# A change to a kernel

A Trainium2 kernel in Tile. Each change is traced through the code before it is run; then its result is given, and at the end why.

## The inputs

From the reference program:

~~~python
D_MODEL = 1024
BATCH = 1
SEQ = 512
DEPTH = 1
CHUNK = 64
D_MIX = D_MODEL
HEAD_DIM = 64
ATT_WIDTH = 3 * D_MIX // 8
ATT_HEADS = ATT_WIDTH // HEAD_DIM
ATT_PAST_CHUNKS = 8
ATT_BAND = (ATT_PAST_CHUNKS + 1) * CHUNK
REL_CLIP = 128
ML_WIDTH = 3 * D_MIX // 8
ML_HEADS = ML_WIDTH // HEAD_DIM
CONV_WIDTH = 4
GLA_WIDTH = D_MIX - ATT_WIDTH - ML_WIDTH
GLA_HEADS = 4
GLA_DV = GLA_WIDTH // GLA_HEADS
GLA_DK = GLA_DV // 2
GLA_KW = GLA_HEADS * GLA_DK
GLA_RANK = 16
GLA_TAU = 16.0
IN_SPLITS = (ATT_WIDTH, ATT_WIDTH, ATT_WIDTH, ATT_WIDTH,
             ML_WIDTH, ML_WIDTH, ML_WIDTH, ML_WIDTH, ML_HEADS, ML_HEADS, ML_WIDTH,
             GLA_KW, GLA_KW, GLA_WIDTH, GLA_RANK, GLA_WIDTH)
D_IN = sum(IN_SPLITS)
EPS = 1e-6
NEG = -1e30
MLA_HEADS = 8
QK_NOPE_DIM = 64
QK_ROPE_DIM = 32
QK_HEAD_DIM = QK_NOPE_DIM + QK_ROPE_DIM
V_HEAD_DIM = 64
Q_LORA_RANK = 256
KV_LORA_RANK = 128
ROPE_THETA = 10000.0
Q_BLOCK = 128
MLA_OUT = MLA_HEADS * V_HEAD_DIM
RWKV_HEADS = 8
def setup_inputs(seed=0):
    out = dict(first_inputs(seed))
    for name, value in second_inputs(seed + 1).items():
        if name != "x":
            out[name + "_2"] = value
    return out
def setup_inputs(seed=0):
    import zlib
    import numpy as np
    out = dict(_drawn_inputs(seed))
    spreads = {}
    factors = {'b_alpha': 2.772,
     'rel_bias': 7.004,
     'q_norm_g_2': 3.966,
     'kv_norm_g_2': 3.301,
     'mla_out_g_2': 4.472,
     'rwkv_w2_2': 8.0,
     'rwkv_a0_2': 4.002,
     'rwkv_a2_2': 4.034,
     'rwkv_k_k_2': 8.0,
     'rwkv_k_a_2': 5.991,
     'rwkv_gn_g_2': 6.605,
     'rwkv_gn_b_2': 7.302,
     'router_b_2': 3.964,
     'exp_b1_2': 8.0,
     'exp_b2_2': 6.427,
     'ln2_g_2': 2.809,
     'ln2_b_2': 2.863}
    for name, (base, spread) in spreads.items():
        noise = np.random.default_rng([zlib.crc32(name.encode()), seed]).standard_normal(out[name].shape)
        drawn = base * np.exp(spread * noise) if base else spread * noise
        out[name] = __import__('jax').numpy.asarray(drawn.astype(out[name].dtype))
    for name, factor in factors.items():
        out[name] = (out[name] * factor).astype(out[name].dtype)
    return out
~~~

## The kernel

This version passes the check below. Parts that the changes do not touch are left out, as marked.

~~~python
import numpy as np
from contextlib import ExitStack
from types import SimpleNamespace
import concourse.bass as bass
from concourse import mybir
F32 = mybir.dt.float32
F32R = mybir.dt.float32r
I32 = mybir.dt.int32
U32 = mybir.dt.uint32
U8 = mybir.dt.uint8
AF = mybir.ActivationFunctionType
OP = mybir.AluOpType
AX = mybir.AxisListType
PSUM = bass.MemoryType.PSUM
P = 128
S = 512
NT = S // P
NI = 2 * NT
D = 1024
KD = D // P
EPS = 1e-6
LN_EPS = 1e-5
GN_EPS = 64e-5
NEG = -1e30
E = 32
# ... lines 26 to 34 stand in the diff
PV = {}
_o = 0
for _n, _w in (("norm_g", 8), ("conv", 24), ("b_alpha", 1), ("bi", 1), ("bf", 1),
               ("mu", 14), ("w0", 4), ("a0", 4), ("k_k", 4), ("k_a", 4), ("r_k", 4), ("emb_g", 8), ("emb_b", 8),
               ("q_g", 2), ("kv_g", 1), ("c", 8), ("ab0", 8), ("ab1", 8), ("ab3", 8), ("ab4", 8), ("ln1_g", 8), ("ln1_b", 8)):
# ... lines 40 to 42 left out
RV = {}
_o = 0
for _n, _w in (("ml_g", 384), ("gla_g", 256), ("final_g", 1024), ("emb_g", 1024), ("emb_b", 1024),
               ("mla_g", 512), ("gn_g", 512), ("gn_b", 512), ("ln1_g", 1024), ("ln1_b", 1024), ("ln2_g", 1024),
               ("ln2_b", 1024), ("router_b", 32), ("ada_b", 6144)):
    RV[_n] = slice(_o, _o + _w)
    _o += _w
RV_N = _o
def constants():
# ... lines 52 to 58 left out
    gm.append(((t // LEVELS[-1] == u // LEVELS[-1]) & (t <= u)).astype(np.float32))
# ... lines 60 to 70 left out
    for n, sz in enumerate((16, 32)):
# ... lines 72 to 75 left out
    c["eye16"] = np.broadcast_to(np.eye(16, dtype=np.float32).reshape(1, 256), (P, 256)).copy()
# ... lines 77 to 85 left out
    c["places"] = np.broadcast_to(np.stack([np.array(PLACES), 32 * np.array(BLOCKS), np.where(e == 0, 2.0 ** 20, 0) - e]),
                                  (P, 3, E)).astype(np.float32)
    c["group"] = (i[:, None] // 32).astype(np.float32)
    c["invf"] = np.broadcast_to((10000.0 ** (-np.arange(0, 32, 2, dtype=np.float64) / 32)).astype(np.float32), (P, 16)).copy()
    return c
class K:
    def __init__(self, tc, nc, I, ctx):
        self.tc, self.nc, self.I, self.ctx = tc, nc, I, ctx
        self.uid = 0
    def pool(self, name, bufs=1, space=None, ctx=None, side=None):
        kw = {} if space is None else {"space": space}
        if side is not None:
            kw["side"] = side
        if space is not bass.MemoryType.DRAM:
            kw["reuse_waits"] = "tile"
        return (ctx or self.ctx).enter_context(self.tc.tile_pool(name=name, bufs=bufs, **kw))
    def t(self, pool, shape, dt=F32, tag=None, bufs=None):
        self.uid += 1
        kw = {}
        if tag is not None:
            kw["tag"] = tag
        if bufs is not None:
            kw["bufs"] = bufs
        return pool.tile(list(shape), dt, name=f"{tag or 't'}_{self.uid}", **kw)
    def unit(self, src, nk, n, parts=None, after=(), gain=None):
# ... lines 111 to 115 left out
        if gain is not None:
            nc.gpsimd.tensor_mul(r, r, gain)
        if parts is None:
# ... lines 119 to 121 left out
        with ExitStack() as order:
            for ins in after:
                order.enter_context(self.tc.issue_after(ins))
            nc.scalar.copy(hi, r)
            nc.vector.tensor_sub(lo, r, hi)
        return hi, lo
    def mm3(self, out, ah, al, bh, bl, first, last):
# ... lines 129 to 131 left out
        return mm(out, al, bh, start=False, stop=last)
    def rsqrt(self, out, x, n, scale, eps):
        self.nc.vector.tensor_scalar(out=out, in0=x, scalar1=scale, scalar2=eps, op0=OP.mult, op1=OP.add)
        return self.nc.gpsimd.tensor_tensor(out=out, in0=out, in1=self.mhalf[:, :n], op=OP.pow)
    def stream(self, ctx, usize, raw, hi, lo, side="right"):
# ... lines 137 to 142 left out
    nc, I = k.nc, k.I
# ... lines 144 to 157 left out
def transpose_split(k, psp, src, nk, hi, lo, scale=None, src_tag=None):
    nc = k.nc
    for kk in range(nk):
        ps = k.t(psp, [P, S], tag="ps")
        for t in range(NT):
            nc.tensor.transpose(ps[:, t * P:(t + 1) * P], src(t, kk), k.ident)
        evac_split(k, ps, hi[:, kk], lo[:, kk], None if scale is None else scale(kk))
def evac_split(k, ps, hi, lo, sc=None):
    nc = k.nc
    if sc is None:
        nc.scalar.copy(hi, ps)
        nc.vector.tensor_sub(lo, ps, hi)
    else:
        nc.scalar.activation(hi, ps, AF.Identity, scale=sc)
        nc.vector.scalar_tensor_tensor(out=lo, in0=ps, scalar=sc, in1=hi.bitcast(F32), op0=OP.mult, op1=OP.subtract)
def block1(k):
    nc, I, tc = k.nc, k.I, k.tc
    st = ExitStack()
    with st:
# ... lines 177 to 182 left out
        y = k.t(yp, [P, NT, D], tag="y")
        w = I["w_in"].rearrange("(k p) n -> p k n", p=P)
        body = ExitStack()
        with body:
# ... lines 187 to 189 left out
            with k.tc.tile_pool(name="x1", bufs=1) as xp:
                junk = k.t(xp, [P, D], tag="junk")
                x = k.t(xp, [P, NT, D], tag="x")
# ... lines 193 to 196 left out
                for t in range(NT):
                    nc.scalar.activation(junk, x[:, t], AF.Square, accum_out=ss[:, t:t + 1])
                    k.rsqrt(rs[:, t:t + 1], ss[:, t:t + 1], 1, 1.0 / D, EPS)
# ... lines 200 to 204 left out
            mod = Mod(k, k.pool("mod", 2, None, mctx, "right"), psb)
            def proj_T(c0, n, evac):
                run_all(proj_T_pieces(c0, n, evac))
            def proj_T_pieces(c0, n, evac):
# ... lines 209 to 211 left out
                for i, (uh, ul) in enumerate(us):
# ... lines 213 to 229 left out
            def proj_tok_pieces(c0, n, evac):
# ... lines 231 to 235 left out
                for i, (uh, ul) in enumerate(us):
# ... lines 237 to 260 left out
        b2 = Block2(k)
# ... lines 262 to 265 left out
        x = k.t(op, [P, NT, D], tag="xr")
        for t in range(NT):
            nc.scalar.dma_start(x[:, t], I["x"][t * P:(t + 1) * P])
        fg = bcast(k, op, "final_g", "fg")
# ... lines 270 to 286 left out
        def finish(ps, t, nh):
            ns = slice(nh * S, (nh + 1) * S)
            xt = x[:, t, ns]
# ... lines 290 to 292 left out
            nc.vector.tensor_mul(xt, xt, fg[:, ns])
            nc.vector.bn_stats(stats[t][:, nh], xt)
            if nh:
                b2.rows(t, x[:, t], stats[t], ss[:, t], ow)
# ... lines 297 to 300 left out
        for n, i in enumerate(order):
# ... lines 302 to 311 left out
        for t in range(NT):
            for i in order:
                product(pss[t], t, i, ur[i])
                if t > 1 and i == order[0]:
                    b2.inputs(t - 2, x[:, t - 2], ow, psp)
            finish(pss[t], t, 1)
        for t in (2, 3):
            b2.inputs(t, x[:, t], ow, psp)
    return b2
def silu2(k, pool, out, ps, n, tag):
    th = k.t(pool, [P, S], tag=tag)[:, :n]
    k.nc.scalar.activation(th, ps, AF.Tanh, scale=0.5)
    k.nc.vector.scalar_tensor_tensor(out=out, in0=th, scalar=1.0, in1=ps, op0=OP.add, op1=OP.mult)
def log_sigmoid(k, pool, out, x, n, rows, bias):
# ... lines 326 to 329 left out
    nc.scalar.activation(a, x, AF.Abs, bias=bias)
    nc.scalar.activation(a, a, AF.Exp, scale=-1.0)
    nc.scalar.activation(a, a, AF.Ln, bias=k.one[rows])
    nc.vector.tensor_scalar(out=m, in0=x, scalar1=bias, scalar2=0.0, op0=OP.add, op1=OP.min)
    nc.vector.tensor_sub(out, m, a)
def gla(k, proj_T, proj_tok, psp, y, ctx, more):
    nc, I = k.nc, k.I
# ... lines 337 to 345 left out
    with k.tc.tile_pool(name="glam", bufs=1) as mp:
# ... lines 347 to 488 left out
def mlstm(k, proj_T, proj_tok, psp, psb, y, mp, mw, more, step, early):
    nc, I = k.nc, k.I
    gctx = ExitStack()
    tp = k.pool("mlt", 1, None, gctx)
    gate = k.t(mp, [P, NT, 38], tag="gate")
    nc.gpsimd.memset(gate, 0.0)
    A = y[:, :, 384:768]
# ... lines 496 to 530 left out
    uT = k.t(mp, [P, NT, 38], tag="uT")
# ... lines 532 to 589 left out
    norm = head_norm(k, mw, num[:, :, :, 0:64], rden.rearrange("p t h -> p (t h)"), A, A, 6, gg)
# ... lines 591 to 597 left out
def attention_inputs(k, a, proj_T_pieces, proj_tok_pieces, ap):
    nc, I = k.nc, k.I
    qk = a.qk = k.t(ap, [P, 6, S], tag="qk")
    v = a.v = k.t(ap, [P, NT, 384], tag="v")
    bias = a.bias = k.t(ap, [P, 6, S], tag="bias")
# ... lines 603 to 617 left out
def attention(k, a, psp, y, aw, step):
    nc = k.nc
    qk, v, bias = a.qk, a.v, a.bias
# ... lines 621 to 638 left out
        st = SimpleNamespace()
# ... lines 640 to 652 left out
    ps = k.t(psp, [P, S], tag="ps")
# ... lines 654 to 697 left out
def bcast(k, pool, name, tag, n=None, off=0, bufs=None, eng=None):
    sl = RV[name]
    n = n or sl.stop - sl.start
    t = k.t(pool, [P, n], tag=tag, bufs=bufs)
    (eng or k.nc.scalar).dma_start(t, k.I["rv"][0:1, sl.start + off:sl.start + off + n].to_broadcast([P, n]))
    return t
# ... lines 704 to 712 left out
    nc, I = k.nc, k.I
# ... lines 714 to 736 left out
        nc.scalar.activation(k.cosn, n, AF.Sin, scale=-1.0, bias=half)
# ... lines 738 to 741 left out
        ps = k.t(psp, [P, S], tag="ps")
# ... lines 743 to 745 left out
class Mod:
# ... lines 747 to 751 left out
        nc.scalar.activation(self.act, c, AF.Tanh, scale=0.5)
# ... lines 753 to 764 left out
        v, kk = divmod(n, KD)
        self.raw.append(k.t(self.pool, [P, D], tag="mraw"))
# ... lines 767 to 780 left out
    def piece(self, v, kk):
# ... lines 782 to 792 left out
        ps = k.t(self.psp, [P, S], tag="ps")
# ... lines 794 to 799 left out
        if v == 5:
            sc, sh = k.modc[:, 2], k.modc[:, 3]
            nc.vector.scalar_tensor_tensor(out=sc, in0=self.cols[:, 2], scalar=1.0, in1=k.pv[:, PV["ab4"]], op0=OP.add, op1=OP.add)
            nc.vector.tensor_mul(sh, sc, k.pv[:, PV["ln1_b"]])
            nc.vector.tensor_mul(sc, sc, k.pv[:, PV["ln1_g"]])
# ... lines 805 to 808 left out
            rows = k.t(self.pool, [P, D], tag="mraw")[:32, :P]
            nc.vector.tensor_copy(rows, ps[:32, :P])
            nc.sync.dma_start(k.modd.rearrange("v (k p) -> (v k) p", p=P), rows)
MR = {n: i for i, n in enumerate(("gt1", "sh2", "sc2", "gt2", "ln1_g", "ln1_b", "emb_g", "emb_b"))}
def mod_rows(k, pool):
# ... lines 814 to 817 left out
    row = lambda sl: k.I["rv"][0, sl].rearrange("(p c) -> p c", p=P)
# ... lines 819 to 825 left out
    sc, sh, g, t = m[:, MR["sc2"]], m[:, MR["sh2"]], m[:, MR["ln1_g"]], b[:, 0]
    nc.vector.tensor_mul(t, m[:, MR["ln1_b"]], sc)
# ... lines 828 to 831 left out
def mod_row(k, pool, name, tag, lo=0, n=D, bufs=None, eng=None):
    t = k.t(pool, [P, n], tag=tag, bufs=bufs)
    v = MR[name]
    (eng or k.nc.scalar).dma_start(t, k.modr[v:v + 1, lo:lo + n].to_broadcast([P, n]))
    return t
def layer_stats(k, pool, x, eps):
    nc = k.nc
    st = k.t(pool, [P, 2, 6], tag="ln_st")
    for j in range(2):
        nc.vector.bn_stats(st[:, j], x[:, j * S:(j + 1) * S])
    mv = k.t(pool, [P, 2], tag="ln_mv")
# ... lines 843 to 849 left out
class Block2:
# ... lines 851 to 860 left out
    def rows(self, t, x, stats, ss, pool):
        k = self.k
        nc = k.nc
        mv = k.t(pool, [P, 2], tag="mv")
# ... lines 865 to 871 left out
        nc.scalar.activation(x, x, AF.Identity, scale=mv[:, 1:2], bias=e[:, 1:2])
        nc.sync.dma_start(self.xd[t * P:(t + 1) * P], x)
    def inputs(self, t, x, pool, psp):
        k = self.k
        nc = k.nc
        if t == 0:
            sc = self.sc = k.t(pool, [P, KD], tag="sc", bufs=1)
            sh = self.sh = k.t(pool, [P, KD], tag="sh", bufs=1)
            nc.vector.scalar_tensor_tensor(out=sc, in0=k.modc[:, 1], scalar=1.0, in1=k.pv[:, PV["emb_g"]], op0=OP.add, op1=OP.mult)
            nc.vector.scalar_tensor_tensor(out=sh, in0=k.modc[:, 1], scalar=1.0, in1=k.pv[:, PV["emb_b"]], op0=OP.add, op1=OP.mult)
            nc.vector.tensor_add(sh, sh, k.modc[:, 0])
        ts = slice(t * P, (t + 1) * P)
        for i in range(2):
            ks = slice(i * 4, i * 4 + 4)
            ps = k.t(psp, [P, S], tag="ps")
            for j in range(4):
                nc.tensor.transpose(ps[:, j * P:(j + 1) * P], x[:, (i * 4 + j) * P:(i * 4 + j + 1) * P], k.ident)
            p3 = ps.rearrange("p (a n) -> p a n", a=4)
            h = k.t(pool, [P, 4, P], tag="hT")
            if i:
                for j in range(4):
                    kk = i * 4 + j
                    nc.scalar.activation(h[:, j], p3[:, j], AF.Identity, scale=self.sc[:, kk:kk + 1], bias=self.sh[:, kk:kk + 1])
            else:
                b3 = lambda a: a[:, ks].unsqueeze(2).to_broadcast([P, 4, P])
                nc.vector.tensor_mul(h, p3, b3(self.sc))
                nc.vector.tensor_add(h, h, b3(self.sh))
            nc.scalar.copy(self.hh[:, ks, ts], h)
            nc.vector.tensor_sub(self.hl[:, ks, ts], h, self.hh[:, ks, ts])
# ... lines 901 to 945 left out
    def residual(self, ctx):
# ... lines 947 to 949 left out
        for nh in range(2):
            ns = slice(nh * S, (nh + 1) * S)
# ... lines 952 to 997 left out
        nc, I = k.nc, k.I
# ... lines 999 to 1033 left out
        k.nc.scalar.activation(out, ps, AF.Identity, scale=self.c["om"][:, f:f + 1])
        k.nc.vector.scalar_tensor_tensor(out=out[:, 1:], in0=ps[:, :S - 1], scalar=k.pv[:, PV["mu"]][:, f:f + 1],
                                         in1=out[:, 1:], op0=OP.mult, op1=OP.add)
    def lora(self):
# ... lines 1038 to 1047 left out
        sh = c["shift"] = k.t(self.rt, [P, 2], tag="shift", bufs=1)
# ... lines 1049 to 1054 left out
        pw, pg, pk = self.proj_T(416 + 1536, 416 + 1664, 416 + 512)
# ... lines 1056 to 1058 left out
        nc.scalar.activation(self.gd, self.gd, AF.Tanh, scale=0.5)
        nc.vector.tensor_scalar(out=self.gd, in0=self.gd, scalar1=0.5, scalar2=0.5, op0=OP.mult, op1=OP.add)
        return pk
    def feature(self, f, km, rm):
# ... lines 1063 to 1067 left out
        T = lambda tag: k.t(rt, [P, S], tag=tag, bufs=1)
        v3 = lambda a: a.rearrange("p (t n) -> p t n", t=NT)
        sq = T("sq")
        nc.scalar.activation(sq, km, AF.Square, scale=k.pv[:, PV["k_k"]][:, f:f + 1])
# ... lines 1072 to 1076 left out
        pw = ps_of()
        nc.tensor.matmul(pw, c["wa2"][0:64, fs], self.wa[0:64], start=True, stop=True)
        th = T("th")
        nc.scalar.activation(th, pw, AF.Tanh, scale=0.5, bias=c["half"][:, f:f + 1])
# ... lines 1081 to 1083 left out
        nc.scalar.activation(ta, pa, AF.Tanh, scale=0.5, bias=c["half"][:, 4 + f:5 + f])
# ... lines 1085 to 1095 left out
        nc.scalar.activation(pd, cs, AF.Exp, scale=-CC, bias=c["shift"][:, 0:1])
# ... lines 1097 to 1121 left out
        kk = T("kh")
# ... lines 1123 to 1132 left out
        ps = k.t(self.psp, [P, S], tag="ps")
# ... lines 1134 to 1177 left out
    def invert(self, f):
# ... lines 1179 to 1183 left out
        T = lambda t: slice(t * P, (t + 1) * P)
# ... lines 1185 to 1225 left out
        py = ps_of()
# ... lines 1227 to 1230 left out
    def chain(self, f):
# ... lines 1232 to 1238 left out
        T = lambda t: slice(t * P, (t + 1) * P)
# ... lines 1240 to 1245 left out
        for t in range(NT):
            mo = k.t(mp, [P, 2, 3, P], tag="mo")
# ... lines 1248 to 1252 left out
            if t % 2 == 0:
                A, B = self.gates(f, t)
            if t < NT - 1:
# ... lines 1256 to 1259 left out
                nc.scalar.copy(kt, ps[:, :2 * P].rearrange("p (a n) -> p a n", a=2))
            yield
            pr = ps_of()
            group = [(hw(a), mo[:, a, 1], q.vt[:, t, hw(a)]) for a in range(2)]
            if state is not None:
                group.append((slice(0, P), q.ar[:, 0, T(t)], state))
            summed(k, pr, group)
            R = k.t(self.rp, [P, P], tag=f"cb{f}")
            nc.scalar.copy(R, pr[:, :P])
# ... lines 1269 to 1276 left out
            if t < NT - 1:
# ... lines 1278 to 1282 left out
                if state is not None:
# ... lines 1284 to 1287 left out
            group = [(hw(a), mo[:, a, 2], q.vt[:, t, hw(a)]) for a in range(2)]
            if state is not None:
                group.append((slice(0, P), q.ar[:, 1, T(t)], state))
            summed(k, po, group + [(hw(a), mo[:, a, 0], SA[:, hw(a)]) for a in range(2)])
            nc.scalar.copy(o[:, t], po[:, :P])
# ... lines 1293 to 1303 left out
    def gates(self, f, t0):
# ... lines 1305 to 1308 left out
        A = k.t(self.mp, [P, 2, P], tag="gA")
        B = k.t(self.mp, [P, 2, P], tag="gB")
        h3 = lambda a: a.rearrange("p t (h d) -> p (t h) d", h=2)
        row = lambda n: c[n][:, fs].unsqueeze(1).to_broadcast([P, 2, P])
# ... lines 1313 to 1317 left out
        nc.vector.tensor_mul(h3(B), h3(q.vt[:, ts]),
                             q.bon[:, ts].rearrange("p t h -> p (t h)").unsqueeze(2).to_broadcast([P, 4, 64]))
        nc.vector.tensor_add(B, B, row("gn_b"))
        nc.vector.tensor_mul(B, pv, B)
        nc.vector.tensor_mul(A, pv, row("gn_g"))
        return A, B
    def group_norm(self, o, A, B):
# ... lines 1325 to 1331 left out
        H = [slice(h * 64, (h + 1) * 64) for h in range(2)]
        for h, hs in enumerate(H):
            nc.scalar.activation(sq, o[:, hs], AF.Square, bias=mean[:, h:h + 1], accum_out=var[:, h:h + 1])
        k.rsqrt(var, var, 2, 1.0 / 64, GN_EPS)
        for h, hs in enumerate(H):
            nc.vector.scalar_tensor_tensor(out=o[:, hs], in0=o[:, hs], scalar=mean[:, h:h + 1], in1=A[:, hs], op0=OP.add, op1=OP.mult)
        for h, hs in enumerate(H):
            nc.vector.scalar_tensor_tensor(out=o[:, hs], in0=o[:, hs], scalar=var[:, h:h + 1], in1=B[:, hs], op0=OP.mult, op1=OP.add)
    def mla_lat(self, lp):
        k = self.k
        nc, I = k.nc, k.I
# ... lines 1343 to 1345 left out
        for ch in range(2):
# ... lines 1347 to 1349 left out
            for i, (uh, ul) in enumerate(us):
# ... lines 1351 to 1358 left out
            for t2 in range(2):
                nc.scalar.copy(lat[:, 2 * t2:2 * t2 + 2, cs], pss[t2][:, :416].rearrange("p (a n) -> p a n", a=2))
        for t in range(NT):
            for j, (a, b) in enumerate(((0, 256), (256, 384))):
# ... lines 1363 to 1370 left out
    def mla_proj(self, ctx):
        k = self.k
        nc, I = k.nc, k.I
        self.mctx = ctx
        ap = self.ap = k.pool("mla", 1, None, ctx, "right")
        self.actx = ExitStack()
        aw = self.aw = k.pool("mlaw", 2, None, self.actx, "right")
        self.cp = k.pool("mlac", 2, None, self.actx, "right")
# ... lines 1379 to 1381 left out
        self.mg = bcast(k, ap, "mla_g", "mla_g")
# ... lines 1383 to 1389 left out
        for j, (a, b, op) in enumerate(((k.cosn, k.sinn, OP.subtract), (k.sinn, k.cosn, OP.add))):
# ... lines 1391 to 1394 left out
        ps = k.t(self.psp, [P, S], tag="ps")
# ... lines 1396 to 1401 left out
        for t in range(NT):
# ... lines 1403 to 1405 left out
            nc.scalar.copy(v[:, t], ps)
    def mla_heads(self, g):
        k = self.k
        nc, I = k.nc, k.I
# ... lines 1410 to 1413 left out
        ps = k.t(self.psp, [P, S], tag="ps")
        k.mm3(ps, uh[:, 0], ul[:, 0], qh[:, 2], ql[:, 2], True, True)
        for a in range(2):
            nc.scalar.copy(kT[0:64, a], ps[a * 64:(a + 1) * 64])
            nc.vector.tensor_copy(kT[64:128, a], k.cst[0:64])
        uh, ul = k.unit(I["w_uq"].rearrange("(k p) n -> p k n", p=P)[:, :, g * 256:(g + 1) * 256], 2, 256)
        for h in range(2):
# ... lines 1421 to 1424 left out
            nc.scalar.copy(qT[0:64, h], ps[0:64])
            nc.vector.tensor_mul(qT[64:128, h], ps[64:128], k.cst[64:128])
        return qT, kT
    def mla_attend(self):
# ... lines 1429 to 1433 left out
        def head(g, i, h, st):
# ... lines 1435 to 1451 left out
            nc.vector.tensor_mul(h3(o, 2), h3(st.po, 2), sums.unsqueeze(2).to_broadcast([P, 2, 64]))
# ... lines 1453 to 1458 left out
            k.rsqrt(rs, rs, 1, 1.0 / S, EPS)
# ... lines 1460 to 1462 left out
        yield from staggered([head(g, i, h, sts[g]) for g in range(4) for i in range(NT) for h in range(2)])
        yield from self.mla_out()
    def mla_out(self):
# ... lines 1466 to 1469 left out
        last = k.t(ap, [P, NT, S], F32R, tag="v")
        mix = [(hi[:, g], lo[:, g]) for g in range(3)] + [(last[:, 0], last[:, 1])]
# ... lines 1472 to 1475 left out
        wp = self.wp = k.pool("mlao", 1, None, self.mctx, "right")
        buf = k.t(ap, [P, NT, S], tag="mixm")
        for nh in range(2):
            ns = slice(nh * S, (nh + 1) * S)
            nc.sync.dma_start(buf[:, nh], k.modr[MR["gt1"]:MR["gt1"] + 1, ns].to_broadcast([P, S]))
        wo = k.I["w_o"].rearrange("(k p) n -> p k n", p=P)
        def units(k0, nh, parts):
            return [k.unit(wo[:, k0 + kk:k0 + kk + 1, nh * S:(nh + 1) * S], 1, S, pp and [a.unsqueeze(1) for a in pp],
                           gain=buf[:, nh:nh + 1] if k0 else None)
                    for kk, pp in enumerate(parts)]
# ... lines 1486 to 1488 left out
        for nh in range(2):
            ns = slice(nh * S, (nh + 1) * S)
            us = units(0, nh, own())
            for t in range(NT):
                ts = slice(t * P, (t + 1) * P)
                x = buf[:, 2 + t % 2]
                nc.sync.dma_start(x, self.base[ts, ns])
                ps = k.t(self.psp, [P, S], tag="ps")
                for kk, (uh, ul) in enumerate(us):
# ... lines 1498 to 1503 left out
                nc.sync.dma_start(self.base[ts, ns], x)
# ... lines 1505 to 1509 left out
        self.us.append(units(4, 1, [(last[:, 2], last[:, 3]), (hi[:, 0], hi[:, 1]), (hi[:, 2], lo[:, 0]), (lo[:, 1], lo[:, 2])]))
    def product(self, t, nh, ps):
        mh, ml = self.mixT[t]
        for kk, (uh, ul) in enumerate(self.us[nh]):
            last = self.k.mm3(ps, mh[:, kk], ml[:, kk], uh[:, 0], ul[:, 0], kk == 0, kk == 3)
        return last.ins
class Tail:
    def __init__(self, k):
        self.k = k
    def setup(self, ctx):
        k = self.k
        nc = k.nc
        mp = self.mp = k.pool("moe", 1, None, ctx, "right")
# ... lines 1523 to 1528 left out
        self.hd = k.t(dp, [S, D], tag="hd")
# ... lines 1530 to 1536 left out
    def ring(self, ctx):
        k = self.k
        k.usize = 2 * D
        if not hasattr(self, "rings"):
            self.rings = [k.pool("rawx", 1, None, ctx, "left")] * EARLY
        else:
            self.rings += [k.pool("rawy", 1, None, ctx, "left")] * (RING - EARLY)
# ... lines 1544 to 1547 left out
        self.k.nc.sync.dma_start(w if len(part.shape) == 2 else w.rearrange("p (h n) -> p h n", h=2), part)
        return w
    def mix_out(self, b):
        k = self.k
        nc, tc = k.nc, k.tc
# ... lines 1553 to 1564 stand in the diff
            self.first = k.t(b.po, [P, P], tag="po")
            def finish(t, nh, ps, r):
                ns = slice(nh * S, (nh + 1) * S)
                x = x3[t][:, ns]
                if nh == 0:
                    r.stats = k.t(pw, [P, 2, 6], tag="bn")
                    r.xT = k.t(pw, [P, KD, P], tag="xT")
                nc.vector.tensor_add(x, x, ps)
                pt = k.t(b.pa, [P, S], tag="pa")
                for j in range(4):
                    nc.tensor.transpose(pt[:, j * P:(j + 1) * P], x[:, j * P:(j + 1) * P], k.ident)
# ... lines 1576 to 1587 stand in the diff
            done = []
            for i in range(n + 4):
                if i < n:
                    ps = k.t(b.pb, [P, S], tag="pb")
                    done.append((ps, b.product(*divmod(i, 2), ps)))
                with tc.issue_after(done[-1][1]):
                    if 1 <= i <= n:
                        t, nh = divmod(i - 1, 2)
                        finish(t, nh, done[i - 1][0], rs[t])
                        if nh:
                            routes.append(self.route(t, rs[t], pw))
                    if i >= n:
                        routes.reverse()
                    routes = [g for g in routes if next(g, routes) is not routes]
            self.after = self.slots(pw, [0], self.first)
    def router(self, psp):
        k = self.k
        nc, I, p = k.nc, k.I, self.mp
        self.rw = k.t(p, [P, KD, E], tag="rws")
        ps = k.t(psp, [P, S], tag="ps")
        with ExitStack() as st:
            rw = k.t(k.pool("rwd", 1, None, st), [P, KD, E], tag="rw")
            nc.scalar.dma_start(rw, I["router_w"].rearrange("(k p) n -> p k n", p=P))
            nc.vector.tensor_mul(self.rw, rw, k.modc[:, 2].unsqueeze(2).to_broadcast([P, KD, E]))
            for kk in range(KD):
                nc.tensor.matmul(ps[:, :E], k.ones, self.rw[:, kk], start=kk == 0, stop=kk == KD - 1)
            for kk in range(KD):
                nc.tensor.matmul(ps[:, E:2 * E], k.modc[:, 3, kk:kk + 1].to_broadcast([P, P]), rw[:, kk], start=kk == 0, stop=kk == KD - 1)
        rb = bcast(k, p, "router_b", "rb")
# ... lines 1617 to 1620 left out
    def biases(self, ctx):
        k = self.k
        self.late = k.pool("late", 1, None, ctx, "right")
        self.b1 = k.t(self.late, [P, 2 * D], tag="b1")
        k.nc.gpsimd.memset(self.b1, 0.0)
        k.nc.scalar.dma_start(self.b1[0:E], k.I["b1"])
    def norm(self, t, r, pool):
        k = self.k
        nc = k.nc
# ... lines 1630 to 1648 stand in the diff
        yield
        pl = k.t(self.psp, [P, S], tag="ps")
        for kk in range(KD):
            nc.tensor.matmul(pl[:, :E], rt.xT[:, kk], self.rw[:, kk], start=kk == 0, stop=kk == KD - 1)
        L = k.t(pool, [P, E], tag="L")
        c = k.t(pool, [P, E], tag="c")
        nc.vector.scalar_tensor_tensor(out=c, in0=self.rsum, scalar=rt.mv[:, 2:3], in1=self.rb, op0=OP.mult, op1=OP.add)
        nc.vector.scalar_tensor_tensor(out=L, in0=pl[:, :E], scalar=rt.mv[:, 1:2], in1=c, op0=OP.mult, op1=OP.add)
# ... lines 1657 to 1674 left out
        nc.scalar.activation(g, v8[:, 0:TOPK], AF.Exp, bias=v8[:, 4:5], accum_out=gs)
        nc.scalar.copy(r.pos[:, t], pp[:, :E])
# ... lines 1677 to 1679 left out
        nc.vector.tensor_mul(tmp, oh, g.unsqueeze(2).to_broadcast([P, TOPK, E]))
# ... lines 1681 to 1684 left out
    def pick(self, pool, ps, e, tiles):
# ... lines 1686 to 1689 left out
        nc.vector.scalar_tensor_tensor(out=pick, in0=r.iota.unsqueeze(1).to_broadcast([P, n, P]), scalar=1.0,
                                       in1=r.pm[:, a:a + n, e:e + 1].to_broadcast([P, n, P]), op0=OP.add, op1=OP.is_equal)
        for i, t in enumerate(tiles):
            nc.tensor.matmul(ps, pick[:, i], r.val[:, t, e], start=t == 0, stop=t == NT - 1)
    def one_hot(self, t, pool):
        r = self.r
        oh = self.k.t(pool, [P, TOPK, E], tag="oh")
        self.k.nc.vector.tensor_tensor(out=oh, in0=r.iota[:, 0:E].unsqueeze(1).to_broadcast([P, TOPK, E]),
                                       in1=r.idf[:, t].unsqueeze(2).to_broadcast([P, TOPK, E]), op=OP.is_equal)
        return oh
    def route_setup(self, pool):
# ... lines 1701 to 1706 left out
        r.before = k.t(pool, [P, NT, E], tag="before")
# ... lines 1708 to 1711 left out
        r.slot = k.t(pool, [P, 2], tag="slot")
# ... lines 1713 to 1728 left out
        self.rows = k.t(pool, [P, E, 4], I32, tag="rows")
        self.gate = k.t(pool, [P, E, 4], tag="gate")
    def slots(self, pool, es, ps=None):
# ... lines 1732 to 1734 left out
        if ps is None:
            ps = k.t(self.psp, [P, S], tag="ps")
            for i, e in enumerate(es):
# ... lines 1738 to 1746 left out
        self.spread_rows(f, n, self.rows[:, es], self.gate[:, es])
        return idx.ins
    def spread_rows(self, f, n, rows, gate):
        k = self.k
        nc = k.nc
        ps = k.t(self.psp, [P, S], tag="ps")
# ... lines 1753 to 1756 left out
        nc.vector.tensor_scalar(out=rows.rearrange("p e b -> p b e"), in0=v[:, :, :, 0], scalar1=4.0, scalar2=self.group,
                                op0=OP.mult, op1=OP.add)
        nc.scalar.copy(gate.rearrange("p e b -> p b e"), v[:, :, :, 1])
    def places_of(self, pool):
# ... lines 1761 to 1787 left out
        for src, dst in ((r.ge, self.gT), (r.pm, mT)):
# ... lines 1789 to 1791 left out
            nc.scalar.copy(dst, pg[W])
        pp = k.t(self.psp, [P, S], tag="ps")
        for i, src in enumerate((self.gT, mT)):
# ... lines 1795 to 1800 left out
    def rest(self, pool):
# ... lines 1802 to 1805 left out
        held = k.t(pool, [E, 1], tag="own")
        nc.vector.tensor_mul(tmp, self.takes[W], self.places[W, 1])
        nc.vector.tensor_reduce(out=held, in_=tmp, axis=AX.X, op=OP.add)
        ps = k.t(self.psp, [P, S], tag="ps")
        nc.tensor.matmul(ps[:, W], held.to_broadcast([E, P]), k.ident[W, W], start=True, stop=True)
        self.held = k.t(pool, [P, E], tag="held")
# ... lines 1812 to 1818 left out
    def make_lists(self, pool):
# ... lines 1820 to 1831 left out
        for t in range(NT):
            tmp = k.t(pool, [P, TOPK, E], tag="tmp")
            nc.vector.tensor_sub(r.pos[:, t], r.pos[:, t], self.held)
            nc.vector.tensor_mul(tmp, self.one_hot(t, pool), r.pos[:, t].unsqueeze(1).to_broadcast([P, TOPK, E]))
# ... lines 1836 to 1841 left out
        for t in range(NT):
            for j in range(TOPK):
# ... lines 1844 to 1846 left out
                for o in scat:
                    tc.declare_no_dep(s.ins, o.ins, reason="each place of the lists is written once")
                scat.append(s)
    def experts(self, ctx):
        k = self.k
        nc, I, tc = k.nc, k.I, k.tc
        self.prev = None
# ... lines 1854 to 1866 stand in the diff
            if j == 0:
                e, takes = 0, k.ident[:, 0:1]
            else:
                e = nc.values_load(self.order[0:1, j:j + 1], engines=[mybir.EngineType.SP], min_val=0, max_val=E - 1)
                takes = self.takes[:, j:j + 1]
            nxt = SimpleNamespace(nb=BLOCKS[j], rows=self.rows[:, j], gate=self.gate[:, j])
            one, nxt.two = self.weight(e)
            then = {}
            if j % 2 == 0 and j + 2 < E:
                then[0] = lambda: self.slots(mw, [j + 2, j + 3])
            if before is not None and before.uT is None:
                then[2] = lambda: self.turn_u(before)
            if j + 1 < E:
                def following():
                    nonlocal x, xg
# ... lines 1882 to 1903 stand in the diff
        self.rest(self.late)
        most = nc.values_load(self.over[0:1, E:E + 1], min_val=0, max_val=S)
        with tc.If(most > 0):
            self.make_lists(mw)
            with tc.For_i(0, E, 1) as e:
# ... lines 1909 to 1914 left out
    def more(self, e, blk):
# ... lines 1916 to 1918 left out
        slots = k.t(self.mw, [P, 2], I32, tag="slots")
        nc.sync.dma_start(slots, self.lists.rearrange("(b p e) two -> b p e two", p=P, e=E)[blk, :, bass.ds(e, 1)]
                          .rearrange("p a two -> p (a two)"))
        takes = k.t(self.mw, [P, 1], tag="pickb")
        nc.vector.tensor_copy(takes, k.ident[:, bass.ds(e, 1)])
        f = k.t(self.mw, [P, 1, 2], tag="f1")
        nc.vector.tensor_copy(f[:, :, 0], slots[:, 0:1])
        nc.vector.tensor_copy(f[:, :, 1], slots[:, 1:2].bitcast(F32))
        rows, gate = (k.t(self.mw, [P, 1, 4], dt, tag=n) for dt, n in ((I32, "rowsb"), (F32, "gateb")))
        self.spread_rows(f, 1, rows, gate)
        x = self.turned(self.gather(slots[:, 0:1]))
        one, two = self.weight(e)
        st = SimpleNamespace(nb=4, rows=rows[:, 0], gate=gate[:, 0], two=two)
# ... lines 1932 to 1934 left out
    def gather(self, slots):
        k = self.k
        xg = k.t(self.mw, [P, D], tag="xg")
        k.nc.gpsimd.indirect_dma_start(out=xg, out_offset=None, in_=self.hd,
                                       in_offset=bass.IndirectOffsetOnAxis(ap=slots, axis=0),
                                       bounds_check=S - 1, oob_is_err=False)
# ... lines 1941 to 1952 stand in the diff
        nc, tc = k.nc, k.tc
        mw = self.mw
        mm = nc.tensor.matmul
        ps = [k.t(self.hp, [P, S], tag="h") for _ in range(st.nb)]
        with ExitStack() as order:
            if self.prev is not None:
                order.enter_context(tc.issue_after(self.prev))
            for i in range(KD):
                if i in then:
                    then[i]()
                w = self.pre.pop(0) if self.pre else self.load(units(i))
                for b in range(st.nb):
                    for c in range(4):
                        last = mm(ps[b][c * 32:(c + 1) * 32], x[:, i, b * 32:(b + 1) * 32], w[:, c * S:(c + 1) * S],
                                  start=i == 0, stop=i == KD - 1)
                if i == KD - 2:
                    pb = k.t(self.psp, [P, S], tag="ps")
                    for c in range(4):
                        mm(pb[c * 32:(c + 1) * 32], takes.to_broadcast([P, 32]), self.b1[:, c * S:(c + 1) * S], start=True, stop=True)
                    bias = k.t(mw, [P, S], tag="bias")
                    nc.scalar.copy(bias, pb)
        self.prev = last.ins
        st.u = [self.swiglu(ps[b], bias) for b in range(st.nb)]
        st.uT = None
    def swiglu(self, ps, bias):
        k = self.k
        nc = k.nc
        mw = self.mw
        h = k.t(mw, [P, S], tag="h")
        nc.vector.tensor_add(h, ps, bias)
        pv = h.rearrange("p (n two) -> p n two", two=2)
        g = k.t(mw, [P, 256], tag="sg")
        l = k.t(mw, [P, 256], tag="sl")
        th = k.t(mw, [P, 256], tag="sth")
        u = k.t(mw, [P, 256], tag="u", bufs=4)
        nc.vector.tensor_scalar_min(g, pv[:, :, 0], LIMIT)
        nc.vector.tensor_scalar(out=l, in0=pv[:, :, 1], scalar1=LIMIT, scalar2=-LIMIT, op0=OP.min, op1=OP.max)
        nc.scalar.activation(th, g, AF.Tanh, scale=0.5 * SWIGLU)
# ... lines 1991 to 1993 left out
    def turn_u(self, st):
        k = self.k
        st.uT = []
        for b0 in range(0, st.nb, 2):
            n = min(2, st.nb - b0)
            ps = k.t(self.psp, [P, S], tag="ps")
            for j in range(2 * n):
# ... lines 2001 to 2007 stand in the diff
        mm = nc.tensor.matmul
        ps = [k.t(self.yp, [P, S], tag="y") for _ in range((st.nb + 1) // 2)]
        of = lambda b: ps[b // 2][:, b % 2 * 256:(b % 2 + 1) * 256]
        with tc.issue_after(self.prev):
            for c in range(4):
                w = (self.pre.pop(0) if self.pre else self.load(st.two(c))).rearrange("p (h n) -> p h n", h=2)
                for h in range(2):
                    for b in range(st.nb):
                        for n in range(4):
                            last = mm(of(b)[n * 32:(n + 1) * 32], st.uT[b][:, h, c * 32:(c + 1) * 32], w[:, h, n * 256:(n + 1) * 256],
                                      start=c + h == 0 and b % 2 == 0,
                                      stop=c == 3 and h == 1 and (b % 2 == 1 or b == st.nb - 1))
        self.prev = last.ins
        yd = self.yd.rearrange("t (n c) -> (t n) c", n=4)
# ... lines 2022 to 2033 stand in the diff
        self.lrow = [mod_row(k, self.mw, name, name, n * S, S, 1, k.nc.gpsimd) for name in ("gt2", "ln1_g", "ln1_b")]
        b2 = k.t(self.mw, [P, S], tag="b2", bufs=1)[0:E]
        k.nc.gpsimd.dma_start(b2, k.I["b2"][:, ns])
        self.lrow.append(b2)
    def last_bias(self, n, t):
        k = self.k
        nc = k.nc
        gt, g, b, b2 = self.lrow
        x = self.x3[t][:, n * S:(n + 1) * S]
        nc.gpsimd.tensor_mul(x, x, g)
        nc.gpsimd.tensor_add(x, x, b)
        ps = k.t(self.psp, [P, S], tag="ps")
        nc.tensor.matmul(ps, self.gT[:, t * P:(t + 1) * P], b2, start=True, stop=True)
        z = k.t(self.mw, [P, S], tag="lbz", bufs=1)
        nc.vector.tensor_mul(z, ps, gt)
# ... lines 2049 to 2065 stand in the diff
            nc.sync.dma_start(ys[t], self.yd[t * P:(t + 1) * P])
# ... lines 2067 to 2083 stand in the diff
                total(t)
            if t:
                norm(t - 1)
def tail(k, t, out):
    with ExitStack() as ctx:
# ... lines 2089 to 2095 left out
def emit(tc, nc, I, out):
    with ExitStack() as ctx:
        k = K(tc, nc, I, ctx)
        setup(k, ctx)
        k.modc = k.t(k.cp, [P, 4, 8], tag="modc")
        dp = k.pool("modd", 1, bass.MemoryType.DRAM)
        k.modd = k.t(dp, [4, D], tag="modd")
        k.modr = k.t(dp, [8, D], tag="modr")
# ... lines 2104 to 2109 left out
def host(inp):
    f = lambda a: np.ascontiguousarray(np.asarray(a))
    col = lambda a: np.asarray(a).reshape(-1, P).T
    pv = np.zeros((P, PV_N), np.float32)
    pv[:, PV["norm_g"]] = col(inp["norm_g"][0])
# ... lines 2115 to 2121 left out
    pv[:, PV["mu"]] = col(mu)
    pv[:, PV["w0"]] = col(g("rwkv_w0_2"))
    pv[:, PV["a0"]] = col(g("rwkv_a0_2"))
    pv[:, PV["k_k"]] = col(g("rwkv_k_k_2"))
    pv[:, PV["k_a"]] = col(g("rwkv_k_a_2"))
    pv[:, PV["r_k"]] = col(g("rwkv_r_k_2"))
    pv[:, PV["emb_g"]] = col(inp["emb_ln_g_2"])
    pv[:, PV["emb_b"]] = col(inp["emb_ln_b_2"])
    pv[:, PV["q_g"]] = col(g("q_norm_g_2"))
    pv[:, PV["kv_g"]] = col(g("kv_norm_g_2"))
    pv[:, PV["c"]] = col(inp["c_2"])
    ab = g("ada_b_2")
    pv[:, PV["ab0"]] = col(ab[0:D])
    for i in (1, 3, 4):
        pv[:, PV["ab%d" % i]] = col(ab[i * D:(i + 1) * D])
    pv[:, PV["ln1_g"]] = col(g("ln1_g_2"))
    pv[:, PV["ln1_b"]] = col(g("ln1_b_2"))
    rv = np.zeros((1, RV_N), np.float32)
    for n, a in (("ml_g", g("ml_norm_g")), ("gla_g", g("gla_norm_g")), ("final_g", inp["final_g"]),
                 ("emb_g", inp["emb_ln_g_2"]), ("emb_b", inp["emb_ln_b_2"]), ("mla_g", g("mla_out_g_2")),
                 ("gn_g", g("rwkv_gn_g_2")), ("gn_b", g("rwkv_gn_b_2")), ("ln1_g", g("ln1_g_2")), ("ln1_b", g("ln1_b_2")),
                 ("ln2_g", g("ln2_g_2")), ("ln2_b", g("ln2_b_2")), ("router_b", g("router_b_2")), ("ada_b", ab)):
        rv[0, RV[n]] = np.asarray(a)
# ... lines 2145 to 2150 left out
    out = {"x": f(inp["x"][0]), "w_in": f(inp["w_in"][0]), "w_out": f(inp["w_out"][0]), "w_alpha": f(inp["w_alpha"][0]),
           "relx": f(relx), "pv": pv, "rv": rv,
# ... lines 2153 to 2155 left out
           "router_w": f(g("router_w_2")), "exp_w1": f(g("exp_w1_2")), "exp_w2": f(g("exp_w2_2").reshape(E, 4, 2, P, D).transpose(0, 1, 3, 2, 4)), "b1": f(g("exp_b1_2")),
           "b2": f(g("exp_b2_2"))}
    out.update(constants())
    return out
def kernel(**inputs):
# ... lines 2161 to 2164 left out
    arrays = {"in_" + n: a for n, a in host(inputs).items()}
    I = {n[3:]: nc.dram_tensor(n, a.shape, mybir.dt.from_np(a.dtype), kind="ExternalInput").ap() for n, a in arrays.items()}
    out = nc.dram_tensor("out", (S, D), F32, kind="ExternalOutput").ap()
# ... lines 2168 to 2170 left out
    return r.results[0]["out"].reshape(1, S, D)
~~~

## The check

Each version is built for the chip and then run in the instruction-level simulator with its race detector on. The run must end, and the outputs must be finite and agree with the reference within bounds. A version can fail by a data race, a semaphore race, a deadlock, NaN or inf, wrong values, a read of memory that it has not written, or a refusal by the build. The simulator fills memory that was never written with NaN and refuses most reads of bytes that still belong to an earlier tile. Tile gives a tile its slot at its first write; tiles of one tag take their slots in the order in which the code first writes them, while other ready work may be reordered; a deadlock over slots is found when the kernel is built. The race detector takes semaphore waits and drains, with what follows from them, as order. Queue order serves between TensorE's matmuls and transposes, except in the row-tile case below; on another engine it does not order a compute instruction's write after an earlier compute instruction's read, whatever the distance. It also counts as data races, when nothing orders them, two engines on one PSUM bank and 32-partition quadrant, reads included; two matmuls from different row tiles of one tiling mode into one bank and quadrant; and two Pool instructions in which different Q7 cores both read or both write the same 16 partitions, the cores being counted from each operand's start partition. A wait on an engine's compute instruction covers its earlier compute instructions. Most reads of SBUF or PSUM bytes last written under another tensor's name are refused, padding included.

## Change 1, to the kernel above

~~~diff
--- before.py
+++ after.py
@@ -26,9 +26,10 @@
 TOPK = 4
 LIMIT = 7.0
 RING = 13
-EARLY = 11
+EARLY = 12
 PLACES = [0] + [r for pair in zip(range(17, E), range(2, 17)) for r in pair]
 PLACES[17:17] = [1]
+PLACES[-2:] = PLACES[:-3:-1]
 BLOCKS = [4 if r == 1 else 3 if r < 17 else 2 for r in PLACES]
 LEVELS = (64, 32, 16, 8)
 SWIGLU = 1.702
@@ -1553,12 +1554,10 @@
         x3 = self.x3 = [k.t(b.mixp, [P, D], tag=f"ar{t}") for t in range(NT)]
         self.yd = b.yd
         with ExitStack() as st:
-            p = k.pool("mo", 1, None, st, "right")
             pw = k.pool("mow", 2, None, st)
             self.psp = b.psp
             for t in range(NT):
                 nc.sync.dma_start(x3[t], b.base[t * P:(t + 1) * P])
-            sc, sh = (mod_row(k, p, n, n) for n in ("sc2", "sh2"))
             one, two = self.weight(0)
             self.loads = -1
             self.pre = [self.load(part) for part in ([one(i) for i in range(KD)] + [two(i) for i in range(4)])[:EARLY]]
@@ -1576,12 +1575,7 @@
                 nc.scalar.copy(r.xT[:, nh * 4:nh * 4 + 4], pt.rearrange("p (a n) -> p a n", a=4))
                 nc.vector.bn_stats(r.stats[:, nh], x)
                 if nh:
-                    scaled = self.norm(t, r, pw)
-                    if t:
-                        with tc.issue_after(scaled):
-                            self.inputs(t - 1, nc.gpsimd, p, sc, sh)
-                    if t == NT - 1:
-                        self.inputs(t, nc.vector, p, sc, sh)
+                    self.norm(t, r, pw)
             n = 2 * NT
             rs = [SimpleNamespace() for _ in range(NT)]
             routes = []
@@ -1630,19 +1624,10 @@
         x = self.x3[t]
         mv = r.mv = k.t(pool, [P, 3], tag="mv")
         nc.vector.bn_aggr(mv[:, 0:2], r.stats)
-        scaled = k.rsqrt(mv[:, 1:2], mv[:, 1:2], 1, 1.0, LN_EPS)
+        k.rsqrt(mv[:, 1:2], mv[:, 1:2], 1, 1.0, LN_EPS)
         nc.vector.scalar_tensor_tensor(out=mv[:, 2:3], in0=mv[:, 0:1], scalar=-1.0, in1=mv[:, 1:2], op0=OP.mult, op1=OP.mult)
         nc.scalar.activation(x, x, AF.Identity, scale=mv[:, 1:2], bias=mv[:, 2:3])
-        return scaled.ins
-    def inputs(self, t, eng, pool, sc, sh):
-        k = self.k
-        nc = k.nc
-        x = self.x3[t]
-        h = k.t(pool, [P, D], tag="h", bufs=2)
-        eng.tensor_mul(h, x, sc)
-        eng.tensor_add(h, h, sh)
-        q = nc.scalar if eng is nc.vector else eng
-        q.dma_start(self.hd[t * P:(t + 1) * P], h)
+        nc.sync.dma_start(self.hd[t * P:(t + 1) * P], x)
     def route(self, t, rt, pool):
         k = self.k
         nc = k.nc
@@ -1854,13 +1839,17 @@
         self.mw = mw = k.pool("moew", 2, None, ctx, "right")
         xg = [k.t(mw, [P, D], tag="xg") for _ in range(2)]
         for x in xg:
-            nc.gpsimd.memset(x, 0.0)
+            nc.vector.memset(x, 0.0)
         xg = self.gather(self.idx[:, 0:1])
         self.pre += [self.load(self.weight(0)[1](i)) for i in range(EARLY - KD, 4)]
         self.biases(ctx)
         x = self.turned(xg)
         self.places_of(self.late)
         self.slots(mw, [1])
+        self.gt2 = k.t(self.late, [P, 256], tag="gt2q")
+        for n in range(4):
+            v = MR["gt2"]
+            nc.scalar.dma_start(self.gt2[n * 32:(n + 1) * 32], k.modr[v:v + 1, n * 256:(n + 1) * 256].to_broadcast([32, 256]))
         xg = self.gather(self.idx[:, 1:2])
         before = None
         for j in range(E):
@@ -1882,22 +1871,24 @@
                     x = self.turned(xg)
                     if j + 2 < E:
                         xg = self.gather(self.idx[:, j + 2:j + 3])
-                then[4] = following
+                if j:
+                    then[4] = following
             self.up(nxt, x, takes, one, then)
             if before is not None:
                 self.down(before)
             if j == 0:
                 self.turn_u(nxt)
                 self.down(nxt)
+                following()
                 nxt = None
             before = nxt
-            with tc.issue_after(self.behind):
+            with tc.issue_after(self.sc):
                 if j in (2, 10):
                     self.last_rows(j // 8)
                 if j == E - 1:
                     self.final_rows()
             if j in LB:
-                with tc.issue_after(self.behind):
+                with tc.issue_after(self.sc):
                     self.last_bias(*divmod(LB.index(j), NT))
         self.turn_u(before)
         self.down(before)
@@ -1941,12 +1932,19 @@
         return xg
     def turned(self, xg):
         k = self.k
+        col = lambda a, kk: k.modc[:, a, kk:kk + 1]
         x = k.t(self.mw, [P, KD, P], tag="x")
         for i in range(2):
             ps = k.t(self.psp, [P, S], tag="ps")
             for j in range(4):
                 k.nc.tensor.transpose(ps[:, j * P:(j + 1) * P], xg[:, (i * 4 + j) * P:(i * 4 + j + 1) * P], k.ident)
-            k.nc.scalar.copy(x[:, i * 4:i * 4 + 4], ps.rearrange("p (a n) -> p a n", a=4))
+            for j in range(4):
+                kk = i * 4 + j
+                if j % 2:
+                    k.nc.vector.tensor_scalar(out=x[:, kk], in0=ps[:, j * P:(j + 1) * P], scalar1=col(2, kk), scalar2=col(3, kk),
+                                              op0=OP.mult, op1=OP.add)
+                else:
+                    k.nc.scalar.activation(x[:, kk], ps[:, j * P:(j + 1) * P], AF.Identity, scale=col(2, kk), bias=col(3, kk))
         return x
     def up(self, st, x, takes, units, then):
         k = self.k
@@ -2001,7 +1999,7 @@
                 k.nc.tensor.transpose(ps[:, j * P:(j + 1) * P], st.u[b0 + j // 2][:, j % 2 * P:(j % 2 + 1) * P], k.ident)
             uT = k.t(self.mw, [P, 4, P], tag="uT")
             st.uT += [uT[:, 0:2], uT[:, 2:4]][:n]
-            self.behind = k.nc.scalar.copy(uT[:, :2 * n], ps[:, :2 * n * P].rearrange("p (a n) -> p a n", a=2 * n)).ins
+            k.nc.scalar.copy(uT[:, :2 * n], ps[:, :2 * n * P].rearrange("p (a n) -> p a n", a=2 * n))
     def down(self, st):
         k = self.k
         nc, tc = k.nc, k.tc
@@ -2022,12 +2020,13 @@
         done = []
         for b in range(st.nb):
             y = k.t(self.mw, [P, 256], tag="y", bufs=4)
-            nc.scalar.activation(y, of(b), AF.Copy, scale=st.gate[:, b:b + 1])
+            nc.vector.scalar_tensor_tensor(out=y, in0=of(b), scalar=st.gate[:, b:b + 1], in1=self.gt2, op0=OP.mult, op1=OP.mult)
             s = nc.gpsimd.indirect_dma_start(out=yd, out_offset=bass.IndirectOffsetOnAxis(ap=st.rows[:, b:b + 1], axis=0),
                                              in_=y, in_offset=None, bounds_check=4 * S - 1, oob_is_err=False, compute_op=OP.add)
             for o in done:
                 tc.declare_no_dep(s.ins, o.ins, reason="each slot of an expert is another row")
             done.append(s)
+        self.sc = s.ins
     def last_rows(self, n):
         k = self.k
         ns = slice(n * S, (n + 1) * S)
@@ -2049,17 +2048,11 @@
         nc.gpsimd.tensor_add(x, x, z)
     def final_rows(self):
         k = self.k
-        tags = iter(("gt2", "ln1_g", "ln1_b", "b2", "lbz", "last"))
-        self.frow = {}
-        for name in ("gt2", "ln2_g", "ln2_b"):
-            get = mod_row if name in MR else bcast
-            args = (lambda n: (n * S, S)) if name in MR else (lambda n: (S, n * S))
-            self.frow[name] = [get(k, self.mw, name, next(tags), *args(n), 1, k.nc.gpsimd) for n in range(2)]
+        self.frow = [bcast(k, self.mw, name, "xg", eng=k.nc.gpsimd) for name in ("ln2_g", "ln2_b")]
     def final(self, out):
         k = self.k
         nc = k.nc
-        gt2, g, b = (self.frow[n] for n in ("gt2", "ln2_g", "ln2_b"))
-        H = [slice(n * S, (n + 1) * S) for n in range(2)]
+        g, b = self.frow
         ys = []
         for t in range(NT):
             ys.append(k.t(self.rings[t], [P, k.usize], tag=f"raw{t}", bufs=1)[:, :D])
@@ -2067,17 +2060,14 @@
         tiny = k.t(self.mw, [P, NT, 4], tag="tiny", bufs=1)
         def total(t):
             x, y, s = self.x3[t], ys[t], tiny[:, t]
-            for n, ns in enumerate(H):
-                nc.vector.tensor_mul(y[:, ns], y[:, ns], gt2[n])
             nc.vector.scalar_tensor_tensor(out=x, in0=x, scalar=1.0, in1=y, op0=OP.mult, op1=OP.add, accum_out=s[:, 0:1])
             nc.vector.tensor_scalar_mul(s[:, 0:1], s[:, 0:1], -1.0 / D)
             nc.scalar.activation(y, x, AF.Square, bias=s[:, 0:1], accum_out=s[:, 1:2])
         def norm(t):
             x, s = self.x3[t], tiny[:, t]
             k.rsqrt(s[:, 1:2], s[:, 1:2], 1, 1.0 / D, LN_EPS)
-            for n, ns in enumerate(H):
-                nc.vector.scalar_tensor_tensor(out=x[:, ns], in0=x[:, ns], scalar=s[:, 0:1], in1=g[n], op0=OP.add, op1=OP.mult)
-                nc.vector.scalar_tensor_tensor(out=x[:, ns], in0=x[:, ns], scalar=s[:, 1:2], in1=b[n], op0=OP.mult, op1=OP.add)
+            nc.vector.scalar_tensor_tensor(out=x, in0=x, scalar=s[:, 0:1], in1=g, op0=OP.add, op1=OP.mult)
+            nc.vector.scalar_tensor_tensor(out=x, in0=x, scalar=s[:, 1:2], in1=b, op0=OP.mult, op1=OP.add)
             nc.sync.dma_start(out[t * P:(t + 1) * P], x)
         for t in range(NT + 1):
             if t < NT:
~~~

### Trace

1. Hunks in order.
 - `EARLY` 11 to 12, and `PLACES[-2:] = PLACES[:-3:-1]`: the ring split, the visiting order, and `BLOCKS` and `places`, which derive from it.
 - `mix_out`: pool `mo`, `sc`, `sh` and the calls of `inputs` go.
 - `norm`/`inputs`: the normalised x now goes to `hd` by a sync DMA.
 - `experts`: vector memset of `xg`; new `gt2q` tile [128, 256] in `late`; `following` moves for j = 0; `issue_after(self.sc)` replaces `self.behind`.
 - `turned`: per-column scale and shift from `modc` at PSUM evacuation.
 - `turn_u`: `behind` goes.
 - `down`: VectorE multiplies by gate and `gt2`; `self.sc` is set.
 - `final_rows`/`final`: two [128, 1024] tiles under tag `xg`; the gt2 multiply goes.

2. Is the order still a permutation? The first list has 1 + 30 = 31 entries and ends 31, 16; inserting 1 at index 17 gives 32. `PLACES[:-3:-1]` is [16, 31], so the tail becomes 16, 31. `BLOCKS[30]` is 3 and `BLOCKS[31]` is 2. The constant `places` is built from the same lists, so host and device agree.

3. Early loads: `one` has KD = 8 parts and `two` 4, so `[:12]` takes all twelve. In `experts`, `range(EARLY - KD, 4)` is `range(4, 4)`, hence empty. Rings are 12 from `rawx` and 13 - 12 = 1 from `rawy`, 13 in all. `rawx` grows by one buffer of 2048 floats, 8 KiB; `mo` gives back `sc`, `sh` and two `h` of 4 KiB each, 16 KiB. The total cannot be formed from the printed lines.

4. Does `hd` carry the right numbers? Formerly h = x*sc2 + sh2. Now x is written raw, and `turned` computes x*`modc[:, 2]` + `modc[:, 3]`. After transposition the partition is the column within block kk, and `col(2, kk)` is [128, 1], so the scalar is per feature. `Mod` sets `modc[:, 2]` to (1 + scale) times `ln1_g` and starts `modc[:, 3]` as that times `ln1_b` before the ln1_g product; lines 805 to 808 are left out, so the remainder of the shift is unseen. `router` already uses columns 2 and 3 as scale and shift on the same normalised x, which agrees. The `last_bias` writes to x come after the DMA in the code and touch the tracked tile, so Tile orders them.

5. Two engines on one PSUM bank in `turned`: ScalarE reads even j, VectorE odd j, all of one `ps` tile. The PSUM page makes concurrent reads a collision, but the Tile table says same-bank pairs of two engines within a tensor are serialized. That closes the bank question. The operands are fp32, one PSUM tensor input with pointer scalars from SBUF.

6. Does `down` multiply by the right gt2 columns? Matmul n writes partitions n*32 to n*32+31 with columns n*256 onward of w. The `gt2q` DMAs fill exactly those partitions from `n * 256:(n + 1) * 256`, four of them covering 128 partitions before the j loop. `scalar_tensor_tensor` has one PSUM input, `of(b)`, and SBUF `gt2`; legal. `yd` now holds the gt2-scaled sum, and `total` adds it without multiplying again. `last_bias` keeps its own `gt`. Consistent.

7. Is `self.sc` set before use? At j = 0 `self.down(nxt)` sets it. At j = 1 `before` is None and no `down` runs; the value from j = 0 stays. At j = 2 `down` for expert 1 renews it before `last_rows(0)`. For j = 0, `following()` runs after `down`, turning the gather of `idx[:, 1:2]` and then gathering `idx[:, 2:3]`, whose slots were made by `then[0]`. The moved call reads nothing unwritten.

8. Now tag `xg`. `mw` is made with bufs 2, and `bcast(k, self.mw, name, "xg", eng=...)` passes no bufs, so the tag has two slots. Middle trip, j = 10: `following` turns one tile and gathers another into a slot freed by an earlier transpose. At j = 29 the last gather (index 31) is made; at j = 30 it is turned, with no new one. At j = 31 `final_rows` writes `ln2_g` and `ln2_b` into both slots. Those can be taken, since both earlier tiles have been transposed.

9. When do these two release? Their readers are the two `scalar_tensor_tensor` lines of `norm(t)` in `final`, reached through `g, b = self.frow`. `final` takes `out`, which `experts(self, ctx)` does not have; the call site in `tail` is left out, but it reads `yd` as the finished sum and so must follow `experts`.

10. Does anything ask for an `xg` slot in between? After the j loop come `self.rest(self.late)` and `with tc.If(most > 0):`, `make_lists(mw)`, `For_i(0, E, 1)`. Lines 1909 to 1914 are left out, but `more(self, e, blk)` takes the loop value e. It runs `x = self.turned(self.gather(slots[:, 0:1]))`, and `gather` begins `xg = k.t(self.mw, [P, D], tag="xg")`, the same pool and tag.

11. Hand count: slot 0 `ln2_g`, slot 1 `ln2_b`, both live until `final`. The gather inside the loop is the first write of a third tile and needs a release. That release depends on instructions of `final`, which stand after the If block. The Tile page says an If is scheduled as a discrete unit whose instructions do not interleave with those outside, and `final` also needs `yd` after the loop's adds. So the gather waits for `final` and `final` waits for the loop. Whether `most` is zero at run time does not matter, as slots are settled at build.

12. Did the removed form avoid this? It used tags `gt2`, `ln1_g`, `ln1_b`, `b2`, `lbz`, `last`, none of which `more`, `gather`, `turned` or `spread_rows` requests in the printed lines. The new tag is therefore what brings the cycle in.

13. Weighing: arithmetic, layouts and bank use hold as far as printed. The one fault is the two `xg` slots held across the overflow loop, met at build on every schedule before any simulated value. The reservation is lines 1909 to 1914, which could only help if they changed the pool. The forecast is a slot deadlock found by the build.

Verdict before the run: it deadlocks (chance of passing: 10 in 100).

### Result

The version deadlocked.

~~~text
DeadlockException: Deadlock detected!
Tile xg_3195_17734 (needed by I-17593, BassTileConditionalBlock from kernel.py::1897) is waiting for a slot of tag 'xg' of pool 'moew' (bufs=2); all of that tag's slots are held by xg_3159_17471, xg_3160_17473.
If the tiles on a line above must be live at the same time, raise bufs= for their tag or give some of them another tag.
  line 2158, in kernel: with tile.TileContext(nc) as tc:
~~~

## Trying a fix

Step 11 found it: xg_3159_17471 and xg_3160_17473 are the two `final_rows` tiles holding both `moewe` slots of tag `xg` in pool `moew`; xg_3195_17734 is the gather of `more` inside the conditional block. The rows need slots that the overflow loop never requests.

~~~diff
--- before.py
+++ after.py
@@ -2049,5 +2049,7 @@
     def final_rows(self):
         k = self.k
-        self.frow = [bcast(k, self.mw, name, "xg", eng=k.nc.gpsimd) for name in ("ln2_g", "ln2_b")]
+        tags = iter(("gt2", "ln1_g", "ln1_b", "b2"))
+        self.frow = [[bcast(k, self.mw, name, next(tags), S, n * S, 1, k.nc.gpsimd) for n in range(2)]
+                     for name in ("ln2_g", "ln2_b")]
     def final(self, out):
         k = self.k
@@ -2067,6 +2069,8 @@
             x, s = self.x3[t], tiny[:, t]
             k.rsqrt(s[:, 1:2], s[:, 1:2], 1, 1.0 / D, LN_EPS)
-            nc.vector.scalar_tensor_tensor(out=x, in0=x, scalar=s[:, 0:1], in1=g, op0=OP.add, op1=OP.mult)
-            nc.vector.scalar_tensor_tensor(out=x, in0=x, scalar=s[:, 1:2], in1=b, op0=OP.mult, op1=OP.add)
+            for n in range(2):
+                ns = slice(n * S, (n + 1) * S)
+                nc.vector.scalar_tensor_tensor(out=x[:, ns], in0=x[:, ns], scalar=s[:, 0:1], in1=g[n], op0=OP.add, op1=OP.mult)
+                nc.vector.scalar_tensor_tensor(out=x[:, ns], in0=x[:, ns], scalar=s[:, 1:2], in1=b[n], op0=OP.mult, op1=OP.add)
             nc.sync.dma_start(out[t * P:(t + 1) * P], x)
         for t in range(NT + 1):
~~~

Four half rows of 512 floats take the single slots of `gt2`, `ln1_g`, `ln1_b` and `b2`. Their earlier tiles are last read by `last_bias`, and the kernel before the change reused them at the same point, so no tag grows and both `xg` slots are free for the loop. The halves cover all 1024 columns. The remaining risk is a fault elsewhere in this wide change that the deadlock hid, such as a race or a space limit. Chance of passing: 82 in 100.

The patched version passed the check.

The run confirms that the deadlock is gone and that no other fault stopped the check; the patched version was not run on a chip. One name needs correcting: in the paragraph before the patch, `moewe` names no pool, and both slots belong to tag `xg` of pool `moew`. That the overflow loop requests none of the four tags used by the patch rests in part on left-out lines, 1909 to 1914 and 1932 to 1934 among them; the build that passed found no slot deadlock there. The patch cures the fault. It gives up the two full-width row tiles and the full-width operations of `norm`, and keeps the rest of the change. The printed lines show no second place to mend.

## Why change 1 failed

The rule that decides the case: a tile first written before an If block and last read by work that depends on the block holds its slot throughout the block, so a tag that the block requests cannot serve it when such tiles hold all of the tag's slots. It follows from the language rule that an If is scheduled as one unit, together with the message. Before the change `final_rows` used "gt2", "ln1_g", "ln1_b", "b2", "lbz" and "last", which kept "xg" free for the loop.

On a chip. The build stops while the instructions are being ordered, so no program exists and nothing reaches a chip.

The trace in hindsight. The forecast was right, by the true cause; steps 8, 10 and 11 decide it, and they hold.

Step 9 rested on the left-out call site in `tail`, and steps 10 and 13 on the left-out loop lines; the message, which names the conditional block as the one needing an `xg` tile and two earlier tiles as still holding both slots, bears their reading out.

Two points that the trace left open are settled by the pass of the patched version, as far as the check goes: the unseen part of `modc[:, 3]` in step 4 gives values within the bounds, and the space total of step 3, with one more `rawx` buffer, fits.

To carry over. When a change moves long-lived tiles onto an existing tag, list every later request of that tag, including those in rarely taken conditional blocks and loops, and check that enough slots are left while the new tiles live.
